# A change to a kernel

A Trainium2 kernel in raw Bass. Each change is traced through the code before it is run; then its result is given, and at the end why.

## The inputs

From the reference program:

~~~python
D_MODEL = 1024
BATCH = 1
SEQ = 512
DEPTH = 2
DEC_BATCH = 1
DEC_SEQ = 32
PAST_LEN = 256
CHUNK = 64
Q_BLOCK = 128
EPS = 1e-6
ROPE_BASE = 10000.0
F32 = jnp.float32
N_AB = DEPTH // 2
N_CD = DEPTH // 2
RET_HEADS = 4
RET_DK = 64
RET_DV = 128
SB_HEADS = 8
SB_DH = 64
BAND_HEADS = 8
BAND_DH = 64
BAND_CHUNKS = 8
BAND_WINDOW = BAND_CHUNKS * CHUNK
REL_CLIP = 128
SSD_HEADS = 8
SSD_P = 64
SSD_GROUPS = 2
SSD_N = 128
SSD_CONV = 4
SSD_INNER = SSD_HEADS * SSD_P
SSD_CONV_DIM = SSD_INNER + 2 * SSD_GROUPS * SSD_N
D_FF = 2816
RET_QK_W = RET_HEADS * RET_DK
RET_V_W = RET_HEADS * RET_DV
SB_W = SB_HEADS * SB_DH
BAND_W = BAND_HEADS * BAND_DH
AB_IN = 2 * RET_QK_W + 2 * RET_V_W + 3 * SB_W
AB_OUT = RET_V_W + SB_W
CD_IN = 3 * BAND_W + SSD_INNER + SSD_CONV_DIM + SSD_HEADS
CD_OUT = BAND_W + SSD_INNER
kernel_name = 'hybrid_streaming_encoder_step'
~~~

The reference program's inputs, by name, type and shape:

~~~text
x_prompt: float32 [1, 512, 1024]
x_sample: float32 [1, 32, 1024]
state_ret: float32 [1, 1, 4, 64, 128]
cache_sb_k: float32 [1, 1, 256, 8, 64]
cache_sb_v: float32 [1, 1, 256, 8, 64]
cache_band_k: float32 [1, 1, 256, 8, 64]
cache_band_v: float32 [1, 1, 256, 8, 64]
state_ssm: float32 [1, 1, 8, 64, 128]
state_conv: float32 [1, 1, 3, 1024]
norm_g: float32 [2, 3, 1024]
ffn_w_in: float32 [2, 2, 1024, 5632]
ffn_w_out: float32 [2, 2, 2816, 1024]
final_g: float32 [1024]
w_in_ab: float32 [1, 1024, 3072]
ret_gain: float32 [1, 512]
w_out_ab: float32 [1, 1024, 1024]
w_in_cd: float32 [1, 1024, 3080]
rel_bias: float32 [1, 8, 257]
conv_w: float32 [1, 4, 1024]
conv_b: float32 [1, 1024]
dt_bias: float32 [1, 8]
a_log: float32 [1, 8]
d_skip: float32 [1, 8]
ssd_gain: float32 [1, 512]
w_out_cd: float32 [1, 1024, 1024]
~~~

## The kernel

This version passes the check below. Parts that the changes do not touch are left out, as marked.

~~~python
from contextlib import ExitStack
import numpy as np
import concourse.bass as bass
from concourse import mybir
ALU = mybir.AluOpType
ACT = mybir.ActivationFunctionType
AXX = mybir.AxisListType.X
F32 = mybir.dt.float32
F32R = mybir.dt.float32r
P = 128
LP, LS = 512, 32
T = LP + LS
# ... lines 13 to 73 left out
def trunk(nc, ins, outs, ret_cdec):
    with ExitStack() as ctx:
# ... lines 76 to 162 left out
        pt = place("pt", [2, 512], F32, tg_at)
        bsm = place("bsm", [2, PAST + LS], F32, u_at)
        kb_t = place("kb_t", [4, PAST], F32, u_at + 10240)
        vb_n = place("vb_n", [2, 512], F32, u_at + 14336)
        assert max(ab_end, cd_end) <= nc.sbuf_usable_end, (ab_end, cd_end, nc.sbuf_usable_end)
        ps = ctx.enter_context(nc.psum_tensor("ps", [P, 8, 512], F32))
        psf = ps[:].rearrange("p b n -> p (b n)")
        def bank(b, lo=0, hi=512, r0=0, r1=P):
            return ps[r0:r1, b, lo:hi]
        def pair(b):
            return ps[:, b:b + 2, 0:HT]
        def halves(ap):
            return ap.rearrange("p (a b) -> p a b", a=2)
        def sem(name):
            return ctx.enter_context(nc.semaphore(name))
        def C(at_, n=P, r0=0, r1=P):
            return const[r0:r1, at_:at_ + n]
        x_loaded = [sem(f"x_loaded{m}") for m in range(DC)]
        par_loaded, const_loaded, tab_loaded = sem("par_loaded"), sem("const_loaded"), sem("tab_loaded")
        cache_loaded, bt_loaded, cdc_loaded = sem("cache_loaded"), sem("bt_loaded"), sem("cdc_loaded")
        raw_loaded = [sem("raw_loaded0"), sem("raw_loaded1")]
        w_high = sem("w_high")
        w_split = [sem("w_split0"), sem("w_split1")]
        prod_done = [sem("prod_done0"), sem("prod_done1")]
        evac = [sem("evac0"), sem("evac1")]
        u_high, u_ready = sem("u_high"), sem("u_ready")
        first_loaded, ones_ready, ss_part = sem("first_loaded"), sem("ones_ready"), sem("ss_part")
        sq_done, ss_added, ss_total, rms_root, rstd_ready = (
            sem("sq_done"), sem("ss_added"), sem("ss_total"), sem("rms_root"), sem("rstd_ready"))
        sil_done, glu_done, act_high, act_ready = (
            sem("sil_done"), sem("glu_done"), sem("act_high"), sem("act_ready"))
        out_done = sem("out_done")
        y_ready = sem("y_ready")
        dve_step, act_step, pool_step = sem("dve_step"), sem("act_step"), sem("pool_step")
        conv_src, tp_done, tp_free = sem("conv_src"), sem("tp_done"), sem("tp_free")
        rot_src, rot_done, rot_free, rg_ready = sem("rot_src"), sem("rot_done"), sem("rot_free"), sem("rg_ready")
        rs_done, rs_att, ro_done, ro_evac, ro_sq, ro_ss, ro_root, ret_mix, cr_ready = (
            sem("rs_done"), sem("rs_att"), sem("ro_done"), sem("ro_evac"), sem("ro_sq"), sem("ro_ss"),
            sem("ro_root"), sem("ret_mix"), sem("cr_ready"))
        kt_done, kd_ready, st_done, st_ready = sem("kt_done"), sem("kd_ready"), sem("st_done"), sem("st_ready")
        qs_ready, skv_out = sem("qs_ready"), [sem("skv_out0"), sem("skv_out1")]
        rqk_ready, half_done, half_free = sem("rqk_ready"), sem("half_done"), sem("half_free")
        z_done, sb_ln, sb_sp, sb_high, cum_done, sb_w, so_done, so_mix = (
            sem("z_done"), sem("sb_ln"), sem("sb_sp"), sem("sb_high"), sem("cum_done"), sem("sb_w"),
            sem("so_done"), sem("so_mix"))
        conv_acc, conv_out, dt_evac, dt_ln, dt_ready, dtn_done, dtn_ready, a_neg = (
            sem("conv_acc"), sem("conv_out"), sem("dt_evac"), sem("dt_ln"), sem("dt_ready"), sem("dtn_done"),
            sem("dtn_ready"), sem("a_neg"))
        z_silu = sem("z_silu")
        g_done, g_exp, cb_done, hl_ready, seg_done, seg_exp, m_ready, xw_ready, y_done, y_sum, yt_done, yz_done = (
            sem("g_done"), sem("g_exp"), sem("cb_done"), sem("hl_ready"), sem("seg_done"), sem("seg_exp"),
            sem("m_ready"), sem("xw_ready"), sem("y_done"), sem("y_sum"), sem("yt_done"), sem("yz_done"))
        s_scaled, sst_ready, sst_loaded, yss_done, y_root, ssd_mix = (
            sem("s_scaled"), sem("sst_ready"), sem("sst_loaded"), sem("yss_done"), sem("y_root"), sem("ssd_mix"))
        bq_ready = sem("bq_ready")
        bs_done, b_max, b_exp, b_norm, bp_done, bp_copied, bo_done, band_mix, bt_masked = (
            sem("bs_done"), sem("b_max"), sem("b_exp"), sem("b_norm"), sem("bp_done"), sem("bp_copied"),
            sem("bo_done"), sem("band_mix"), sem("bt_masked"))
        y_sq, conv_left = sem("y_sq"), sem("conv_left")
        stages = []
        for f in range(2):
            stages += [(ins["wf_in"][f, 0], GC, DC), (ins["wf_out"][f, 0], DC // 2, GC),
                       (ins["wf_in"][f, 1], GC, DC), (ins["wf_out"][f, 1], DC // 2, GC)]
            if f == 0:
                stages += [(ins["w_ab"], 12, DC), (ins["w_abo"][0], DC // 2, DC // 2),
                           (ins["w_abo"][1], DC // 2, DC // 2)]
        for f in range(2, 4):
            stages += [(ins["wf_in"][f, 0], GC, DC), (ins["wf_out"][f, 0], DC // 2, GC),
                       (ins["wf_in"][f, 1], GC, DC), (ins["wf_out"][f, 1], DC // 2, GC)]
            if f == 2:
                stages += [(ins["w_bv"], 2, DC), (ins["w_dt"], 1, DC), (ins["w_cd"], 10, DC),
                           (ins["w_cdo"][0], DC // 2, DC // 2), (ins["w_cdo"][1], DC // 2, DC // 2)]
        STAGE = {}
        pairs, slot = 0, [0, 0]
        for n, (arr, count, K) in enumerate(stages):
            lone = arr is ins["w_dt"]
            STAGE[n] = (pairs, slot[0], slot[1], count, K, lone)
            pairs += count
            slot = [slot[0] + count, slot[1] + (0 if lone else count)]
        FFN_STAGE = [0, 7, 11, 20]
# ... lines 243 to 251 stand in the diff
        LAST = SB_H
        def pairs_loop(eng, n, body):
            first, _, _, count, _, _ = STAGE[n]
            if count >= 2:
                with eng.Fori(0, count // 2) as i:
                    for j in range(2):
                        body(2 * i + j, (first + j) % 2, i, j)
            if count % 2:
                body(count - 1, (first + count - 1) % 2, count // 2, 0)
        ctx.enter_context(nc.allow_non_contiguous_dma(reason="small tables"))
        block = ctx.enter_context(nc.Block())
        @block.sync
        def _(sp):
            for n, (arr, count, K) in enumerate(stages):
                first, c0, c1, _, _, lone = STAGE[n]
                width = (1 if lone else 2) * K * P
                def load(i, par_, *_):
                    sp.dma_start(wraw[:, par_, 0:width], arr[i]).then_inc(raw_loaded[par_], 16)
                def load_after(i, par_, *_):
                    sp.wait_ge(w_split[1], c1 + i - 1)
                    load(i, par_)
                if n == 0:
                    sp.dma_start(wraw[:, 0, 0:K * P], arr[0][:, 0:K * P]).then_inc(first_loaded, 16)
                    for m in range(1, DC, 2):
                        sp.dma_start(x[:, m, :], ins["x"][m]).then_inc(x_loaded[m], 16)
                    sp.dma_start(wraw[:, 0, K * P:2 * K * P], arr[0][:, K * P:2 * K * P]).then_inc(raw_loaded[0], 16)
                    sp.wait_ge(x_loaded[DC - 1], 16)
                    load(1, 1)
                    with sp.Fori(1, count // 2) as it:
                        for j in range(2):
                            load_after(2 * it + j, j)
                    load_after(count - 1, (count - 1) % 2)
                elif n == CD_IN:
                    for i in range(count):
                        if i == 1:
                            sp.wait_ge(w_split[0], c0)
                        sp.wait_ge(w_split[1], c1 + max(i - 1, 0))
                        load(i, (first + i) % 2)
                else:
                    pairs_loop(sp, n, load_after)
        @block.gpsimd
        def _(pool):
            high = ctx.enter_context(pool.register("highs"))
            pool.reg_mov(high, 0)
            for n, (arr, count, K) in enumerate(stages):
                first, c0, c1, _, _, lone = STAGE[n]
                per = 1 if lone else 2
                def split(i, par_, it, j):
                    start = n == 0 and isinstance(i, int) and i == 0
                    if not start:
                        pool.wait_ge(raw_loaded[par_], 16 * ((first + j) // 2 + 1 + it))
                    for s in range(per):
                        if start:
                            pool.wait_ge((first_loaded, raw_loaded[0])[s], 16)
                        if not isinstance(i, int) or (c0, c1)[s] + i:
                            pool.wait_ge(prod_done[s], (c0, c1)[s] + i)
                        pool.reg_add(high, high, 1)
                        raw = wraw[:, par_, s * K * P:(s + 1) * K * P]
                        nc.gpsimd.tensor_scalar(wh[:, s, 0:K * P], raw, 1.0, 1.0, ALU.mult,
                                                ALU.mult).then_inc(w_high, 1)
                        pool.wait_ge(w_high, pool.snap(high))
                        nc.gpsimd.tensor_tensor(wl[:, s, 0:K * P], raw, wh[:, s, 0:K * P].bitcast(F32),
                                                ALU.subtract).then_inc(w_split[s], 1)
                if n == 0:
                    split(0, 0, 0, 0)
                    split(1, 1, 0, 1)
                    with pool.Fori(1, count // 2) as it:
                        for j in range(2):
                            split(2 * it + j, j, it, j)
                    split(count - 1, (count - 1) % 2, count // 2, 0)
                else:
                    pairs_loop(pool, n, split)
        @block.tensor
        def _(pe):
            def product(s, c, K, act_t, ready, base, k0=0, mixes=None, b0=0):
                pe.wait_ge(w_split[s], c + 1)
                if not isinstance(c, int) or c:
                    pe.wait_ge(evac[s], c)
                for k in range(K):
                    if ready is not None:
# ... lines 332 to 747 left out
            def part(n):
                m, half = n // 2, n % 2
                s, p_ = chunks[m]
                if n == 0:
                    pe.wait_ge(evac[0], c0 + 4)
                elif n == 2:
                    pe.wait_ge(half_free, HALVES_AB + 1)
                elif half and m:
                    pe.wait_ge(half_free, HALVES_AB + m + 1)
                elif m:
                    s_, q_ = chunks[m - 1]
                    pe.wait_ge(evac[s_], (c0, c1)[s_] + q_ + 1)
                half_product(s, (c0, c1)[s] + p_, DC, u, half, 4 if n == 1 else 0)
# ... lines 761 to 826 left out
            def band_s(n):
                c, t = BAND[n]
                B = 2 + 2 * (n % 2)
                if n >= 2:
                    pe.wait_ge(b_max, 2 * (n - 1))
                elif n == 0:
                    pe.wait_ge(seg_exp, 5)
                else:
                    pe.wait_ge(sst_ready, 10)
                if t < TILES:
                    w = (t + 1) * P
                    for e in range(2):
                        r = slice(64 * e, 64 * e + 64)
                        last = nc.tensor.matmul(bank(B + e, 0, w), bq_t[r, c, t * P:(t + 1) * P], bk_t[r, c, 0:w],
                                                start=True, stop=True)
                else:
                    pe.wait_ge(cdc_loaded, 64)
                    pe.wait_ge(bq_ready, 1)
                    for g in range(2):
                        for i in range(2):
                            nc.tensor.matmul(bank(B + g, 0, PAST, 64 * i, 64 * i + 64), bqz[:, 2 * g + i, :, :],
                                             kb_t[:, 2 * g + i, :], start=True, stop=True, skip_group_check=True)
                        for i in range(2):
                            last = nc.tensor.matmul(bank(B + g, PAST, PAST + LS, 64 * i, 64 * i + 64),
                                                    bqz[:, 2 * g + i, :, :], bk_t[:, 2 * g + i, LP:T],
                                                    start=True, stop=True, skip_group_check=True)
                last.then_inc(bs_done, 1)
            def band_turn(n):
                c, t = BAND[n]
                pe.wait_ge(b_norm, n + 1)
                if n:
                    pe.wait_ge(bp_copied, n)
                else:
                    pe.wait_ge(y_root, 1)
                p_ = pr[n % 2]
                for e in range(2):
                    if t < TILES:
                        for j in range(t + 1):
                            last = nc.tensor.transpose(bank(6 + e, j * P, (j + 1) * P), p_[:, e, j * P:(j + 1) * P],
                                                       C(C_ID))
                    else:
                        for j in range(3):
                            m = P if j < 2 else LS
                            last = nc.tensor.transpose(bank(6 + e, j * P, (j + 1) * P, 0, m),
                                                       p_[:, e, j * P:j * P + m], C(C_ID))
                last.then_inc(bp_done, 1)
            def band_out(n):
                c, t = BAND[n]
                pe.wait_ge(bp_copied, n + 1)
                mixed = sum(t_ >= TILES - 1 for _, t_ in BAND[:n])
                if mixed and BAND[n - 1][1] >= TILES - 1:
                    pe.wait_ge(band_mix, mixed)
                if t < TILES:
                    for j in range(t + 1):
                        for e in range(2):
                            h, b = 2 * c + e, 64 * e
                            last = nc.tensor.matmul(bank(1, t * P, (t + 1) * P, b, b + 64),
                                                    bv_n[:, j, h * 64:(h + 1) * 64], pt[:, e, j * P:(j + 1) * P],
                                                    start=(j == 0), stop=(j == t), skip_group_check=True)
                else:
                    for cc in range(4):
                        for j in range(3):
                            m = P if j < 2 else LS
                            for e in range(2):
                                h, b = 2 * cc + e, 64 * e
                                v = vb_n[:, j, h * 64:(h + 1) * 64] if j < 2 else bv_n[0:LS, 4, h * 64:(h + 1) * 64]
                                at_ = j * P + LS * (h % 4)
                                last = nc.tensor.matmul(bank(1, cc * LS, (cc + 1) * LS, b, b + 64), v,
                                                        pt[0:m, h // 4, at_:at_ + LS], start=(j == 0), stop=(j == 2),
                                                        skip_group_check=True)
                last.then_inc(bo_done, 1)
            _, o0, o1, _, KO, _ = STAGE[CD_SSD]
            def ssd_product(j):
                m, half = j // 2, j % 2
                s, c = m % 2, (o0, o1)[m % 2] + m // 2
                if half:
                    pe.wait_ge(half_free, HALVES_CD + m + 1)
                elif m == 0:
                    pe.wait_ge(evac[1], c1 + 10)
                    pe.wait_ge(ssd_mix, 4)
                else:
                    pe.wait_ge(evac[(m - 1) % 2], (o0, o1)[(m - 1) % 2] + (m - 1) // 2 + 1)
                half_product(s, c, KO, a, half, 0)
            part(0)
            part(1)
            part(2)
            pe.wait_ge(conv_out, 4)
            pe.wait_ge(evac[1], c1 + 4)
            pe.wait_ge(dtn_ready, 1)
            ssd_sums(0)
# ... lines 917 to 949 stand in the diff
                    product(s, (c0, c1)[s] + i, K, a, band_mix, 0, 4, [4, 4, 4, 5], 2)
            ffn(3, 5)
            sum_squares(6)
        @block.scalar
        def _(act):
            steps = [0]
            def link(ins_):
                steps[0] += 1
                ins_.then_inc(act_step, 1)
                act.wait_ge(act_step, steps[0])
            act.dma_start(par[:], ins["par"]).then_inc(par_loaded, 16)
            for m in range(0, DC, 2):
                act.dma_start(x[:, m, :], ins["x"][m]).then_inc(x_loaded[m], 16)
            def square(n, m, wait_x):
                wait_x()
                if n == 0:
                    if m >= 2:
                        act.wait_ge(ss_part, m - 1)
                else:
                    act.wait_ge(ss_added, (DC - 1) * (n - 1) + (max(m - 2, 1) if m >= 2 else 0))
                nc.scalar.activation(sq[:, m % 2, :], x[:, m, :], ACT.Square).then_inc(sq_done, 1)
            def root(n):
                act.wait_ge(ss_total, n + 1)
                if n:
                    act.wait_ge(rstd_ready, n)
                nc.scalar.activation(halves(rms[:]), pair(4), ACT.Sqrt, bias=par[:, P_EPS:P_EPS + 1],
                                     scale=1.0 / D).then_inc(rms_root, 1)
            def squares_after(stage, n):
                _, c0, c1, _, _, _ = STAGE[stage]
                for m in range(DC):
                    square(n, m, lambda: act.wait_ge(evac[m % 2], (c0, c1)[m % 2] + m // 2 + 1))
            def ffn(f, n):
                root(n)
                for g in range(G):
                    _, c0, _, _, _, _ = STAGE[FFN_STAGE[f] + 2 * g]
                    with act.Fori(0, GC) as i:
                        act.wait_ge(evac[0], c0 + i + 1)
                        nc.scalar.activation(sil[:], tg[:, 0, :], ACT.Silu).then_inc(sil_done, 1)
                squares_after(FFN_STAGE[f] + 3, n + 1)
            turned = [0]
            def take_turned(dst, lo):
                act.wait_ge(tp_done, turned[0] + 1)
                nc.scalar.copy(dst[:, 0:TILES, lo:lo + P], bank(6).rearrange("p (t c) -> p t c", t=TILES))
                nc.scalar.copy(dst[0:LS, 4, lo:lo + P], bank(7, 0, P, 0, LS)).then_inc(tp_free, 1)
                turned[0] += 1
            for m in range(DC):
                square(0, m, lambda: act.wait_ge(x_loaded[m], 16))
            act.dma_start(const[:], ins["const"]).then_inc(const_loaded, 16)
            act.dma_start(tab[:], ins["tab"]).then_inc(tab_loaded, 16)
            act.wait_ge(par_loaded, 16)
            ffn(0, 0)
            root(1)
            act.dma_start(s0[:], ins["s_ret"]).then_inc(cache_loaded, 16)
            for c in range(4):
                take_turned(rv_n, c * P)
            for c in range(4):
                act.wait_ge(evac[c % 2], STAGE[AB_IN][1 + c % 2] + 2 + c // 2 + 1)
                act.dma_start(outs["sv"][c], tg[:, c % 2, :]).then_inc(skv_out[c % 2], 16)
                take_turned(sv_n, c * P)
            _, c0, c1, _, _, _ = STAGE[AB_IN]
            for c in range(4):
                p_, s = 6 + c // 2, c % 2
                act.wait_ge(evac[s], (c0, c1)[s] + p_ + 1)
                nc.scalar.activation(rg[:, c, :], tg[:, s, :], ACT.Silu).then_inc(rg_ready, 1)
            RET_SEQ = [1, 3, 4, 5]
            def ret_square(h):
                act.wait_ge(ro_evac, RET_SEQ[h])
                nc.scalar.activation(rsq[:, h, 0:LP], ro[:, h, 0:LP], ACT.Square).then_inc(ro_sq, 1)
            def ret_root(h):
                act.wait_ge(ro_ss, h + 2)
                nc.scalar.activation(rsq[:, h, 0:LP], bank(4), ACT.Sqrt,
                                     bias=par[:, P_EPS:P_EPS + 1], scale=1.0 / RET_DV).then_inc(ro_root, 1)
            ret_square(0)
            act.wait_ge(ro_evac, 2)
            nc.scalar.activation(rsq[:, :, LP:T], ro[:, :, LP:T], ACT.Square).then_inc(ro_sq, 1)
            ret_square(1)
            act.wait_ge(ro_ss, 1)
            nc.scalar.activation(rsq[:, :, LP:T], bank(5, 0, P).rearrange("p (h q) -> p h q", h=RET_H), ACT.Sqrt,
                                 bias=par[:, P_EPS:P_EPS + 1], scale=1.0 / RET_DV).then_inc(ro_root, 1)
            ret_root(0)
# ... lines 1030 to 1172 left out
            for n in range(BAND_N):
                band_copy(n)
                if n + 2 < BAND_N:
# ... lines 1176 to 1196 left out
        def _(dve):
# ... lines 1198 to 1305 left out
            def part(n, half):
                s, p_ = chunks[n]
                cols_ = slice(half * HT, (half + 1) * HT)
                if p_ == 7:
                    dst, factor = tg[:, s, cols_], 1.0
                    dve.wait_ge(rg_ready, 1 + s)
                elif p_ < 10:
                    dst, factor = sq_t[:, 2 * (p_ - 8) + s, cols_], DH ** -0.5
                else:
                    dst, factor = sk_t[:, 2 * (p_ - 10) + s, cols_], 1.0
                if half:
                    dve.wait_ge(prod_done[s], count(p_, s))
                else:
                    dve.wait_ge(half_done, n + 1)
                V.scalar_tensor_tensor(dst, bank(7 - half, 0, HT), factor, rstd[:, cols_], ALU.mult,
                                       ALU.mult).then_inc(evac[s] if half else half_free, 1)
# ... lines 1322 to 1551 left out
                    dve.wait_ge(a_neg, 1)
                    V.tensor_scalar(dtda[32:40, :], dtda[0:8, :], ea[0:8, :], -1.0, ALU.mult,
                                    ALU.mult).then_inc(dt_ready, 1)
            chunks = [(s, p_) for p_ in range(4, 10) for s in range(2)]
            def part_evac(n):
                m, half = n // 2, n % 2
                s, p_ = chunks[m]
                cols_ = slice(half * HT, (half + 1) * HT)
                dst = zs[:, m, cols_] if m < 4 else (bq_t, bk_t)[m % 2][:, (m - 4) // 2, cols_]
                if half:
                    dve.wait_ge(prod_done[s], count(p_, s))
                else:
                    dve.wait_ge(half_done, HALVES_AB + m + 1)
                V.scalar_tensor_tensor(dst, bank(4 if n == 1 else 0, 0, HT),
                                       DH ** -0.5 if m >= 4 and m % 2 == 0 else 1.0, rstd[:, cols_],
                                       ALU.mult, ALU.mult).then_inc(evac[s] if half else half_free, 1)
            def heads(ap, n, width=64):
                return ap.unsqueeze(2).broadcast_to([n, SSD_H, width])
            def head_rows(ap, n=P):
                return ap[0:n, :].rearrange("p (h d) -> p h d", h=SSD_H)
            def ssd_gates(t):
                n = P if t < TILES else LS
                if t:
                    dve.wait_ge(seg_done, t)
                V.tensor_tensor(hl[0:n, :, 0:n], C(C_GT, n, 0, n).unsqueeze(1).broadcast_to([n, SSD_H, n]),
                                heads(dtn[0:n, t, 32:40], n, n), ALU.mult).then_inc(hl_ready, 1)
            def ssd_inputs(t):
                n = P if t < TILES else LS
                X3 = head_rows(xs_n[:, t, :], n)
                if t:
                    dve.wait_ge(s_scaled, t)
                    dve.wait_ge(y_done, t)
                link(V.tensor_tensor(head_rows(xd, n), X3, heads(dtn[0:n, t, 0:8], n), ALU.mult))
                dve.wait_ge(g_exp, t + 1)
                V.tensor_tensor(head_rows(xw, n), head_rows(xd, n), heads(eg[0:n, t % 2, 8:16], n),
                                ALU.mult).then_inc(xw_ready, 1)
                link(V.tensor_tensor(cbm[0:n, :, 0:n], bank(1, 256, 512, 0, n).rearrange(
                    "p (g c) -> p g c", g=2)[:, :, 0:n], C(C_LE, n, 0, n).unsqueeze(1).broadcast_to(
                    [n, SSD_G, n]), ALU.mult))
                V.tensor_tensor(head_rows(yt, n), X3, heads(par[0:n, P_DSKIP:P_DSKIP + 8], n), ALU.mult)
            def ssd_matrix(t):
                n = P if t < TILES else LS
                dve.wait_ge(seg_exp, t + 1)
                for g in range(SSD_G):
                    sg = seg[0:n, 4 * g:4 * g + 4, 0:n]
                    last = V.tensor_tensor(sg, sg, cbm[0:n, g:g + 1, 0:n].broadcast_to([n, 4, n]), ALU.mult)
                last.then_inc(m_ready, 1)
            def ssd_sum(t):
                n = P if t < TILES else LS
                S = sst[:, 0 if t < TILES else 1, :]
                dve.wait_ge(y_done, t + 1)
                if t:
                    dve.wait_ge(yt_done, t)
                link(V.tensor_tensor(head_rows(yn, n), head_rows(bank(4), n), heads(eg[0:n, t % 2, 0:8], n),
                                     ALU.mult))
                link(V.tensor_tensor(yn[0:n, :], yn[0:n, :], yt[0:n, :], ALU.add))
                V.tensor_tensor(yn[0:n, :], bank(5, 0, 512, 0, n), yn[0:n, :], ALU.add).then_inc(y_sum, 1)
                dve.wait_ge(s_scaled, t + 1)
                V.tensor_tensor(head_rows(S), head_rows(S), heads(eg[:, t % 2, 16:24], P),
                                ALU.mult).then_inc(sst_ready, 1)
                dve.wait_ge(sst_ready, 2 * t + 1)
                V.tensor_tensor(S, bank(6), S, ALU.add).then_inc(sst_ready, 1)
                dve.wait_ge(sst_ready, 2 * t + 2)
            def ssd_gate(t):
                n = P if t < TILES else LS
                dve.wait_ge(yt_done, t + 1)
                V.tensor_tensor(zs[:, :, t * P:t * P + n], bank(7).rearrange("p (c r) -> p c r", c=4)[:, :, 0:n],
                                zs[:, :, t * P:t * P + n], ALU.mult).then_inc(yz_done, 1)
            part_evac(0)
            dve.wait_ge(dtn_done, 1)
            V.tensor_copy(dtn[:, 0:TILES, :], bank(6, 0, 160).rearrange("p (t c) -> p t c", t=TILES))
            V.tensor_copy(dtn[0:LS, 4, :], bank(6, 160, 200, 0, LS)).then_inc(dtn_ready, 1)
            dve.wait_ge(dtn_ready, 1)
            ssd_gates(0)
            part_evac(1)
            dve.wait_ge(conv_out, 4)
            V.memset(sst[:, 0, :], 0.0).then_inc(sst_loaded, 1)
            part_evac(2)
            ssd_inputs(0)
            ssd_matrix(0)
# ... lines 1632 to 1657 stand in the diff
            def ssd_scale(c):
                link(V.scalar_tensor_tensor(zs[:, c, :], zs[:, c, :], par[:, P_SSD + c:P_SSD + c + 1], rms[:],
                                            ALU.mult, ALU.mult))
                link(V.tensor_scalar(a[:, c, 0, :], zs[:, c, :], 1.0, None, ALU.mult))
                V.tensor_tensor(a[:, c, 1, :], zs[:, c, :], a[:, c, 0, :].bitcast(F32),
                                ALU.subtract).then_inc(ssd_mix, 1)
            _, o0, o1, _, _, _ = STAGE[CD_SSD]
            def ssd_add(j):
                m, half = j // 2, j % 2
                s = m % 2
                cols_ = slice(half * HT, (half + 1) * HT)
                if half:
                    dve.wait_ge(prod_done[s], (o0, o1)[s] + m // 2 + 1)
                else:
                    dve.wait_ge(half_done, HALVES_CD + m + 1)
                V.scalar_tensor_tensor(x[:, m, cols_], bank(0, 0, HT), 1.0, x[:, m, cols_], ALU.mult,
                                       ALU.add).then_inc(evac[s] if half else half_free, 1)
            def band_max(n):
                c, t = BAND[n]
                B = 2 + 2 * (n % 2)
                dve.wait_ge(bs_done, n + 1)
                if n == 0:
                    dve.wait_ge(seg_done, 5)
                elif n >= 2:
                    dve.wait_ge(bp_done, n - 1)
                w = (t + 1) * P if t < TILES else PAST + LS
                for e in range(2):
                    bias = bt[:, 2 * c + e, (3 - t) * P:512] if t < TILES else bsm[:, e, :]
                    V.tensor_tensor_reduce(pr[n % 2][:, e, 0:w], bank(B + e, 0, w), bias, -1.0, 3e38,
                                           ALU.add, ALU.min, bst[:, n % 2, 0, e:e + 1]).then_inc(b_max, 1)
            def band_scale(n):
                c, t = BAND[n]
                w = (t + 1) * P if t < TILES else PAST + LS
                b = bst[:, n % 2, :, :]
                dve.wait_ge(b_exp, 2 * n + 2)
                link(V.reciprocal(b[:, 2, :], b[:, 1, :]))
                for e in range(2):
                    p_ = pr[n % 2][:, e, 0:w]
                    last = V.tensor_scalar(p_, p_, b[:, 2, e:e + 1], None, ALU.mult)
                last.then_inc(b_norm, 1)
            def band_mix_(n):
                c, t = BAND[n]
                dve.wait_ge(bo_done, n + 1)
                if t < TILES:
                    src, hi, lo = bank(1), a[:, 4 + c, 0, 0:LP], a[:, 4 + c, 1, 0:LP]
                else:
                    src = bank(1, 0, P).rearrange("p (c q) -> p c q", c=4)
                    hi, lo = a[:, 4:8, 0, LP:T], a[:, 4:8, 1, LP:T]
                link(V.tensor_scalar(hi, src, 1.0, None, ALU.mult))
                V.tensor_tensor(lo, src, hi.bitcast(F32), ALU.subtract).then_inc(band_mix, 1)
# ... lines 1708 to 1729 stand in the diff
                        last = V.tensor_copy(bqz[r, :, i, :], bq_t[r, :, LP:T])
# ... lines 1731 to 1738 stand in the diff
            inv_rms(6)
            for m in range(DC):
                V.scalar_tensor_tensor(yout[:, m, :], x[:, m, :], par[:, P_FINAL + m:P_FINAL + m + 1], rstd[:],
                                       ALU.mult, ALU.mult).then_inc(y_ready, 1)
def kernel(x_prompt, x_sample, state_ret, cache_sb_k, cache_sb_v, cache_band_k, cache_band_v,
           state_ssm, state_conv, norm_g, ffn_w_in, ffn_w_out, final_g, w_in_ab, ret_gain, w_out_ab,
           w_in_cd, rel_bias, conv_w, conv_b, dt_bias, a_log, d_skip, ssd_gain, w_out_cd):
    import concourse.bacc as bacc
    from concourse.bass_utils import run_bass_kernel_spmd
    f = lambda v: np.asarray(v)
    const, tab, ret_cdec = tables()
    def cols(v):
        return f(v).reshape(-1, P).T
    def pairs_of(w, order, K):
        w = f(w).reshape(K, P, -1, P)[:, :, order]
        w = w.reshape(K, P, len(order) // 2, 2, P).transpose(2, 1, 3, 0, 4)
        return np.ascontiguousarray(w).reshape(len(order) // 2, P, 2 * K * P)
    par = np.zeros((P, NPAR), np.float32)
    par[:, P_NORM:P_NORM + 48] = f(norm_g).reshape(6 * DC, P).T
    par[:, P_FINAL:P_FINAL + 8] = cols(final_g)
    par[:, P_RET:P_RET + 4] = cols(ret_gain)
    par[:, P_SSD:P_SSD + 4] = cols(ssd_gain)
    par[:, P_CW:P_CW + 32] = f(conv_w).reshape(TAPS * DC, P).T
    par[:, P_CB:P_CB + 8] = cols(conv_b)
    par[0:8, P_DTB] = f(dt_bias)[0]
    par[0:8, P_ALOG] = f(a_log)[0]
    par[:, P_DSKIP:P_DSKIP + 8] = f(d_skip)[0][None]
    par[:, P_EPS] = EPS
    par[:, P_EPS + 1] = 1.0
    xcat = np.concatenate([f(x_prompt)[0], f(x_sample)[0]], 0)
    wi, wo = f(ffn_w_in).reshape(4, D, 2 * FF), f(ffn_w_out).reshape(4, FF, D)
    order = [[b for j in range(g * GC, (g + 1) * GC) for b in (j, FC + j)] for g in range(G)]
    wf_in = np.stack([np.stack([pairs_of(wi[i], order[g], DC) for g in range(G)]) for i in range(4)])
    wf_out = np.stack([np.stack([pairs_of(wo[i, g * GC * P:(g + 1) * GC * P], list(range(DC)), GC)
                                 for g in range(G)]) for i in range(4)])
    ab = [4, 5, 6, 7, 20, 21, 22, 23, 0, 1, 2, 3, 8, 9, 10, 11] + list(range(12, 20))
    cd = list(range(16, 24)) + list(range(12, 16)) + [0, 4, 1, 5, 2, 6, 3, 7]
    wcd = f(w_in_cd)[0]
    w_dt = np.zeros((D, P), np.float32)
    w_dt[:, 0:SSD_H] = wcd[:, 24 * P:]
    wcdo = f(w_out_cd)[0].reshape(2, 512, D)[::-1]
    def keys_t(v):
        return np.ascontiguousarray(f(v)[0, 0].reshape(PAST, 4, P).transpose(2, 1, 0))
    def vals(v):
        return np.ascontiguousarray(f(v)[0, 0].reshape(2, P, 512).transpose(1, 0, 2))
    ext = np.pad(f(rel_bias)[0][:, 1:257], ((0, 0), (0, 383)), mode="edge")
    idx = np.arange(P)[:, None] - np.arange(512)[None, :] + 511
    arrays = {
        "x": np.ascontiguousarray(xcat.T).reshape(DC, P, T),
        "const": const, "tab": tab, "par": par,
        "wf_in": wf_in, "wf_out": wf_out,
        "w_ab": pairs_of(f(w_in_ab)[0], ab, DC),
        "w_abo": np.stack([pairs_of(f(w_out_ab)[0][512 * i:512 * i + 512], list(range(DC)), DC // 2)
                           for i in range(2)]),
        "w_bv": pairs_of(wcd[:, :24 * P], [8, 9, 10, 11], DC),
        "w_cd": pairs_of(wcd[:, :24 * P], cd, DC),
        "w_dt": np.ascontiguousarray(w_dt.reshape(DC, P, P).transpose(1, 0, 2)).reshape(1, P, DC * P),
        "w_cdo": np.stack([pairs_of(wcdo[i], list(range(DC)), DC // 2) for i in range(2)]),
        "kc": keys_t(cache_sb_k), "vc": vals(cache_sb_v), "kb": keys_t(cache_band_k), "vb": vals(cache_band_v),
        "s_ret": np.ascontiguousarray(f(state_ret)[0, 0].reshape(2, P, P).transpose(1, 0, 2)),
        "s_ssm": np.ascontiguousarray(f(state_ssm)[0, 0].transpose(2, 0, 1)).reshape(P, 512),
        "conv": np.ascontiguousarray(f(state_conv)[0, 0].reshape(3, DC, P).transpose(2, 1, 0)),
        "bias_s": np.ascontiguousarray(ext[:, idx[0:LS, P:P + PAST + LS]].reshape(2, P, PAST + LS).transpose(1, 0, 2)),
        "bias": np.ascontiguousarray(ext[:, idx].transpose(1, 0, 2)),
    }
    out_shapes = {
        "y": (DC, P, T), "sk": (4, P, T), "sv": (4, P, T), "bk": (4, P, T), "bv": (4, P, T),
        "p_ret": (P, 2, P), "s_ret": (P, 2, P), "ssm": (P, 2, 512), "conv": (P, DC, 2, 3),
    }
    nc = bacc.Bacc("TRN2", target_bir_lowering=False, num_devices=1)
    ins = {k: nc.dram_tensor("in_" + k, v.shape, F32, kind="ExternalInput").ap() for k, v in arrays.items()}
    outs = {k: nc.dram_tensor("out_" + k, v, F32, kind="ExternalOutput").ap() for k, v in out_shapes.items()}
    trunk(nc, ins, outs, ret_cdec)
    r = run_bass_kernel_spmd(nc, [{"in_" + k: v for k, v in arrays.items()}], core_ids=[0]).results[0]
    o = {k: np.asarray(r["out_" + k]) for k in out_shapes}
    y = o["y"].reshape(D, T).T
    rows = {k: o[k].reshape(512, T).T for k in ("sk", "sv", "bk", "bv")}
    def part(k, lo, hi):
        return np.ascontiguousarray(rows[k][lo:hi]).reshape(1, 1, hi - lo, 8, 64)
    def ret(v):
# ... lines 1819 to 1828 left out
~~~

## The check

Each version is built for the chip and then run in the instruction-level simulator with its race detector on. The run must end, and the outputs must be finite and agree with the reference within bounds. A version can fail by a data race, a semaphore race, a deadlock, NaN or inf, wrong values, a read of memory that it has not written, or a refusal by the build. The simulator fills memory that was never written with NaN and refuses most reads of bytes that still belong to an earlier tile.

## Change 1, to the kernel above

~~~diff
--- before.py
+++ after.py
@@ -243,9 +243,7 @@
         AB_IN, AB_RET, AB_OUT, CD_V, CD_DT, CD_IN, CD_SSD, CD_OUT = 4, 5, 6, 15, 16, 17, 18, 19
         BAND = [(c, t) for c in range(3) for t in range(TILES)] + [(3, TILES)] + [(3, t) for t in range(TILES)]
         BAND_N = len(BAND)
-        IN_AT = {0: 20, 1: 21, 2: 22, 3: 23}
-        SECOND_AT = [6, 10, 15]
-        FIRST_OUT = [p_ - 4 + sum(q < p_ for q in SECOND_AT) for p_ in range(BAND_N)]
+        FIRST_OUT = [p_ - 1 for p_ in range(BAND_N)]
         CD_CHUNKS = 12
         HALVES_AB, HALVES_CD = 10 + DC, 10 + DC + CD_CHUNKS
         HEADS = list(range(4)) + [SB_H] + list(range(4, SB_H))
@@ -917,33 +915,30 @@
             part(3)
             for t in range(TILES):
                 ssd_states(t)
-                part(3 * t + 4)
+                part(4 * t + 4)
                 ssd_out(t)
-                part(3 * t + 5)
+                part(4 * t + 5)
                 ssd_sums(t + 1)
-                part(3 * t + 6)
+                part(4 * t + 6)
                 ssd_turn(t)
+                part(4 * t + 7)
             ssd_states(TILES)
-            part(16)
+            part(20)
             ssd_out(TILES)
-            part(17)
+            part(21)
             ssd_turn(TILES)
-            part(18)
+            part(22)
+            band_s(0)
             ssd_squares()
-            band_s(0)
             band_s(1)
-            part(19)
+            part(23)
             for n in range(BAND_N):
                 band_turn(n)
-                if n in IN_AT:
-                    part(IN_AT[n])
-                else:
+                if n:
                     ssd_product(FIRST_OUT[n])
                 if n + 2 < BAND_N:
                     band_s(n + 2)
                 band_out(n)
-                if n in SECOND_AT:
-                    ssd_product(FIRST_OUT[n] + 1)
             _, c0, c1, count, K, _ = STAGE[CD_OUT]
             for i in range(count):
                 for s in range(2):
@@ -1632,26 +1627,24 @@
             part_evac(3)
             ssd_gates(1)
             for t in range(TILES):
-                part_evac(3 * t + 4)
+                part_evac(4 * t + 4)
                 ssd_sum(t)
-                part_evac(3 * t + 5)
+                part_evac(4 * t + 5)
                 ssd_inputs(t + 1)
-                part_evac(3 * t + 6)
+                part_evac(4 * t + 6)
                 ssd_matrix(t + 1)
                 if t + 2 <= TILES:
                     ssd_gates(t + 2)
+                part_evac(4 * t + 7)
                 if t == 0:
                     link(V.memset(bqz[:], 0.0))
-                if t == 1:
                     dve.wait_ge(z_silu, 4)
-                    ssd_gate(0)
-                if t:
-                    ssd_gate(t)
-            part_evac(16)
+                ssd_gate(t)
+            part_evac(20)
             ssd_sum(TILES)
-            part_evac(17)
+            part_evac(21)
             ssd_gate(TILES)
-            part_evac(18)
+            part_evac(22)
             def ssd_inverse():
                 dve.wait_ge(y_root, 1)
                 link(V.reciprocal(rms[:], rms[:]))
@@ -1708,22 +1701,23 @@
             dve.wait_ge(bt_masked, 1)
             band_max(0)
             band_max(1)
-            part_evac(19)
+            part_evac(23)
+            ssd_inverse()
             band_scale(0)
-            ssd_inverse()
+            ssd_scale(0)
+            ssd_scale(1)
             for n in range(BAND_N):
                 if n + 1 < BAND_N:
                     band_scale(n + 1)
-                if n in IN_AT:
-                    part_evac(IN_AT[n])
-                else:
+                if n == 0:
+                    ssd_scale(2)
+                    ssd_scale(3)
+                if n:
                     ssd_add(FIRST_OUT[n])
                 if n + 2 < BAND_N:
                     if BAND[n + 2][1] == TILES:
                         dve.wait_ge(cdc_loaded, 64)
                     band_max(n + 2)
-                if n < 4:
-                    ssd_scale(n)
                 if n == 4:
                     for i in range(2):
                         r = slice(64 * i, 64 * i + 64)
@@ -1731,8 +1725,6 @@
                     last.then_inc(bq_ready, 1)
                 if BAND[n][1] >= TILES - 1:
                     band_mix_(n)
-                if n in SECOND_AT:
-                    ssd_add(FIRST_OUT[n] + 1)
             residual(CD_OUT, 1.0, 5, 2)
             dve.wait_ge(conv_left, 32)
             ffn(3, 5)
~~~

### Trace

1. Hunks in order.
- Hunk 1: `IN_AT` and `SECOND_AT` go; `FIRST_OUT[n] = n - 1`.
- Hunk 2 (PE): four `part` calls per SSD tile instead of three; tail parts are 20 to 23; `band_s(0)` moves ahead of `ssd_squares()`; the band loop issues one `ssd_product` for each n from 1. Banks 0, 4 (n==1), 2/3; sems `half_free`, `evac`, `half_done`.
- Hunk 3 (DVE): `part_evac` mirrors this; `dve.wait_ge(z_silu, 4)` and `ssd_gate(0)` move to t=0. Buffers `zs`, `bq_t`, `bk_t`, bank 7.
- Hunk 4 (DVE): `part_evac(23)`, `ssd_inverse()` before `band_scale(0)`, `ssd_scale(0)` to `(3)` earlier; one `ssd_add` per n. Buffers `rms`, `zs`, `a`, `x`.
- Hunk 5 (DVE): the second `ssd_add` is removed.

2. Do the indices cover everything once? `CD_CHUNKS = 12` gives 24 halves. Both engines run 0..3, then 4t+4..4t+7 for t=0..3: 4..7, 8..11, 12..15, 16..19; then 20, 21, 22, 23. All 24, ascending. `BAND_N` = 12+1+4 = 17. `FIRST_OUT[1..16]` = 0..15, the 16 halves of the DC=8 output blocks. `FIRST_OUT[0] = -1` is never used because both sides say `if n:`. The old mapping also gave 16: thirteen first calls plus three second ones, ending with 15 at n=16. No name `IN_AT` or `SECOND_AT` remains in the printed lines.

3. Bank 0 handoff. `part(4)` (m=2) waits on `evac` of chunk 1; `part(7)` (m=3, half) waits `half_free >= HALVES_AB + 4`, given by `part_evac(6)`. `part(22)` (m=11) waits on `evac` of chunk 10, given by `part_evac(21)`. `part(23)` waits `HALVES_AB + 12`, given by `part_evac(22)`. `ssd_product(0)` waits `evac[1] >= c1 + 10`: the last chunk is (s=1, p_=9), which brings the count to c1+10 at `part_evac(23)`. Every PE write of bank 0 follows the DVE read before it.

4. SSD loop at t=0, across engines. PE: states(0), part(4), out(0), part(5), sums(1), part(6), turn(0), part(7). DVE: evac 4, sum(0), evac 5, inputs(1), evac 6, matrix(1), gates(2), evac 7, memset, wait `z_silu` 4, gate(0). `ssd_matrix(1)` needs `seg_exp` 2, fed by sums(1), which PE issues before part(6). `ssd_gates(2)` needs `seg_done` 2, also sums(1). `ssd_turn(0)` can need `y_sum` 1, made in sum(0). `part(7)` needs only `part_evac(6)`. `ssd_gate(0)` needs `yt_done` 1, from turn(0), issued before part(7). This closes between PE and DVE.

5. Can `z_silu` reach 4 at t=0? Its inputs are `zs` chunks 0..3, complete at `part_evac(7)`, which now precedes the wait. Before, `part_evac(7)` opened t=1, after `ssd_matrix(1)`, so ACT already had to place the fourth Silu after the second `seg_exp`; that order still works. The danger is the other side: if ACT issued the fourth Silu after the exponentials of tile 2, those would need sums(2), which PE reaches only after `part(9)`, and `part(9)` waits on `part_evac(8)`, behind the DVE wait. That would be a cycle. ACT lines 1030 to 1172 are left out, so the position is not shown. Nothing printed establishes the cycle; it stays a residual risk.

6. Middle and last tiles. t=1: PE states(1), part 8, out(1), part 9, sums(2), part 10, turn(1), part 11. If turn(1) waits for bank 7 to be drained, `yz_done` 1 was given at t=0. At t=3: DVE evac 16, sum(3), evac 17, inputs(4), evac 18, matrix(4), no gates(5), evac 19, gate(3). Tail: evac 20, sum(4), evac 21, gate(4), evac 22, matching PE part(20), out(4), part(21), turn(4), part(22). No side waits ahead of its partner.

7. `band_s(0)` before `ssd_squares()`. It writes banks 2 and 3 after `pe.wait_ge(seg_exp, 5)`. It reads `bq_t` and `bk_t` c=0, chunks 4 and 5, parts 8..11, whose evacuation PE observed at part(12) and earlier. Could the squares occupy banks 2/3? The body is left out, but `band_turn(0)`, which writes banks 6/7, holds for `y_root`; `band_s(1)` takes 4/5 right after the squares with only `sst_ready` 10. Those waits point to 6/7 for the squares. For ordering, `band_s(0)` waits only on ACT's fifth `seg_exp`, which precedes `ssd_matrix(4)` completing, so it cannot hold up the squares for ever.

8. Band start. DVE: max(0), max(1), evac 23, inverse, scale(0). `band_max(1)` needs `bs_done` 2, and PE issues `band_s(1)` before part(23). `ssd_inverse` needs `y_root` 1; the squares precede part(23) on PE. Could ACT do `b_exp` before `y_root`? Its exponentials need only the two `b_max` groups, which come earlier, so either ACT order runs. No cycle appears.

9. Loop trips. n=0: PE turn(0), s(2), out(0); DVE scale(1), ssd_scale(2), (3), `band_max(2)` needing `bs_done` 3 and `bp_done` 1. `b_norm` 1 came from scale(0). n=1: PE turn(1), ssd_product(0) needing `ssd_mix` 4 (all four issued at n=0 or before), s(3); DVE scale(2), ssd_add(0), max(3). `band_scale(2)` needs the exponentials of max(2), done in n=0. n=10: `band_s(12)` reads `bk_t` c=3; `ssd_product(0)` already observed c1+10. n=16: turn(16), product(15), out(16); DVE add(15), mix(16). The following `CD_OUT` product finds `evac` complete.

10. Earlier writes of `a` and `zs`. The Trainium skill's Vector engine page warns that the DRAIN does not make a same-engine read-after-write safe. `ssd_scale` reads `rms` after `link(V.reciprocal(rms[:], rms[:]))`, and `zs` and `a[:, c, 0, :]` after their own `link` waits. The square and the matmul reads behind `y_root` are over. `bqz` is copied from `bq_t` at n==4, after `half_done` from a PE that had waited for those evacuations. Its memset is linked.

11. Overlays. `kb_t`, `vb_n` and `bsm` lie over `u_at`, and `u` now dies earlier than before, so later cache loads gain slack. Placement of `bq_t`, `bk_t` and `a` is in omitted lines; no printed line shows an alias with live SSD data. No new operand form or allocation arises.

12. Weighing. Indices, bank 0 handoff, weight order, half counts and band dependencies all match on the printed lines. The riskiest new access is `ssd_gate(0)` at t=0, guarded by `dve.wait_ge(z_silu, 4)` for data and `yt_done` 1 for bank 7. The one possible failure is a deadlock if ACT places its fourth Silu late. The forecast is a pass.

Verdict before the run: it passes the check (chance of passing: 80 in 100).

### Result

The version passed the check. It also gave the right result on a Trainium2 chip.

## Why change 1 passed

A near version deadlocked:

~~~text
DeadlockException: Deadlock detected!
simulate(): machine quiescent with 10 timeline(s) still parked — deadlock:
  Core 0: PE waits for DVE, DVE waits for PE.
  The program has branches, so an instruction said to be still to come may never run.
  Core 0: PE is stuck at I-7737 (EventSemaphore, just before kernel.py:345): ssd_mix (Sem202) is 3 and must be >= 4. DVE I-11230 (TensorTensor, kernel.py:1655) would add 1, but comes 11 instructions after I-11216, where DVE is stuck.
[cut]
~~~

From that version to this one:

~~~diff
--- before.py
+++ after.py
@@ -1706,9 +1706,11 @@
             band_scale(0)
             ssd_scale(0)
+            ssd_scale(1)
             for n in range(BAND_N):
                 if n + 1 < BAND_N:
                     band_scale(n + 1)
-                if n < 3:
-                    ssd_scale(n + 1)
+                if n == 0:
+                    ssd_scale(2)
+                    ssd_scale(3)
                 if n:
                     ssd_add(FIRST_OUT[n])
~~~

The tightest place is the handshake around `ssd_product(0)`, issued at n=1. PE first waits `pe.wait_ge(ssd_mix, 4)`. DVE reaches `ssd_add(0)` at n=1 and waits on `half_done`, which that product must raise. So all four `ssd_mix` increments must come earlier in DVE order. This version issues `ssd_scale(0)` and `ssd_scale(1)` before the loop, and (2) and (3) under `if n == 0:`, so the count is 4 before `ssd_add(0)`.

The near version had `ssd_scale(0)` before the loop and `ssd_scale(n + 1)` for n < 3. At n=1 only scales 0, 1 and 2 had been issued, a count of 3; the fourth stood at n=2, behind `ssd_add(0)`. The message agrees: PE is stuck with "ssd_mix (Sem202) is 3 and must be >= 4", and the missing increment comes 11 instructions after I-11216, where DVE is stuck. The wait at I-11216 is cut; it is likely the `half_done` wait of `ssd_add(0)`. The deciding rule comes from the code's waits and in-order issue on each engine: an increment that releases a wait must not stand behind an instruction needing that wait's result.

The trace in hindsight. Step 9 decided it: "ssd_product(0) needing `ssd_mix` 4 (all four issued at n=0 or before)" is the condition the near version broke. Step 12 ranked `ssd_gate(0)` as the riskiest access, while the near version failed at `ssd_mix`. Step 5 left the place of the fourth Silu on ACT open; the pass settles that no such cycle occurs. Step 7 guessed the banks of `ssd_squares`, step 8 the needs of ACT's exponentials, and step 11 the buffer placement, all on left-out lines; the run shows no fault there, and the chip gave the right result too.

To carry over. When matrix products are moved earlier in a PE/DVE loop, count the increments DVE has issued before its first wait on that product's result, and compare the count with the threshold PE waits for before the product.
